# A change to a kernel

A Trainium2 kernel in raw Bass. Each change is traced through the code before it is run; then its result is given, and at the end why.

## The inputs

From the reference program:

~~~python
D_MODEL = 1024
BATCH = 1
SEQ = 1024
DEPTH = 2
GLA_HEADS = 4
GLA_DK = 32
GLA_DV = 64
GLA_RANK = 16
GLA_GATE_TEMP = 16.0
DIFF_HEADS = 4
DIFF_HD = 64
DIFF_DV = 2 * DIFF_HD
HGRN_HEADS = 4
HGRN_DK = 64
HGRN_DV = 64
CHUNK = 16
Q_BLOCK = 128
ROPE_THETA = 10000.0
EPS = 1e-6
F_FLOOR = 1e-30
GLA_W = GLA_HEADS * GLA_DV
DIFF_W = DIFF_HEADS * DIFF_DV
HGRN_W = HGRN_HEADS * HGRN_DV
MIX_W = GLA_W + DIFF_W + HGRN_W
IN_SIZES = (
    GLA_HEADS * GLA_DK, GLA_HEADS * GLA_DK, GLA_W, GLA_W, GLA_RANK, GLA_RANK,
    DIFF_HEADS * 2 * DIFF_HD, DIFF_HEADS * 2 * DIFF_HD, DIFF_W, DIFF_W,
    HGRN_HEADS * HGRN_DK, HGRN_HEADS * HGRN_DK, HGRN_HEADS * HGRN_DK, HGRN_W, HGRN_W,
)
IN_W = sum(IN_SIZES)
DEPTH_2 = 1
CHUNK_2 = 64
PLE_DIM = 256
D_MIX = D_MODEL
D_CONV = D_MIX // 2
D_LRU = D_MIX - D_CONV
CONV_HEADS = 8
LRU_HEADS = 8
LRU_HEAD_DIM = D_LRU // LRU_HEADS
CONV_WIDTH = 31
LRU_CONV_WIDTH = 4
LRU_C = 8.0
N_GROUPS = 4
EXPERTS_PER_GROUP = 8
TOP_K = 2
def setup_inputs(seed=0):
    out = dict(first_inputs(seed))
    for name, value in second_inputs(seed + 1).items():
        if name != "x":
            out[name + "_2"] = value
    return out
def setup_inputs(seed=0):
    import zlib
    import numpy as np
    out = dict(_drawn_inputs(seed))
    spreads = {}
    factors = {'conv_dw_b_2': 3.787,
     'conv_ln_g_2': 3.069,
     'conv_ln_b_2': 5.168,
     'lru_b_r_2': 46.23,
     'lru_b_i_2': 29.845,
     'b_group_2': 5.073,
     'b_expert_2': 5.536,
     'g_ple_2': 8.0,
     'g_ple_proj_2': 3.886}
    for name, (base, spread) in spreads.items():
        noise = np.random.default_rng([zlib.crc32(name.encode()), seed]).standard_normal(out[name].shape)
        drawn = base * np.exp(spread * noise) if base else spread * noise
        out[name] = __import__('jax').numpy.asarray(drawn.astype(out[name].dtype))
    for name, factor in factors.items():
        out[name] = (out[name] * factor).astype(out[name].dtype)
    return out
~~~

## The kernel

This version passes the check below. Parts that the changes do not touch are left out, as marked.

~~~python
from contextlib import ExitStack
import math
import numpy as np
import concourse.bass as bass
from concourse import mybir
F32 = mybir.dt.float32
I32 = mybir.dt.int32
U32 = mybir.dt.uint32
ALU = mybir.AluOpType
ACT = mybir.ActivationFunctionType
AX = mybir.AxisListType
P = 128
D = 1024
SEQ = 1024
DEPTH = 2
KT = D // P
TT = SEQ // P
HALF = 512
EPS = 1e-6
F_FLOOR = 1e-30
GLA_HEADS, GLA_DK, GLA_DV, GLA_RANK, GATE_TEMP = 4, 32, 64, 16, 16.0
# ... lines 22 to 26 left out
(GQ, GK, GV, GG, GAF, GAB, DQ, DK, DV, DG, HQ, HZF, HZB, HI, HG) = IN_OFF[:-1]
ROPE_THETA = 10000.0
C_PRE, C_BA, C_GLAN, C_HGRNN, C_LB, C_FLAG, C_DN, C_N = 0, 8, 10, 11, 12, 16, 17, 18
R_POST, R_LQ, R_LINIT, R_N = 0, 1024, 1280, 1282
S_LQ, S_LINIT, S_N = 0, 256, 258
K_ID, K_H, K_COS, K_SIN, K_LM, K_NH, K_EPS, K_N = 0, 128, 256, 1280, 2304, 3200, 3201, 3202
class Signal:
    def __init__(self, sem, keys):
        self.sem = sem
        self.order = {k: n + 1 for n, k in enumerate(keys)}
# ... lines 37 to 40 left out
class Chain:
    def __init__(self, eng, sem):
        self.eng, self.sem, self.n = eng, sem, 0
# ... lines 44 to 47 left out
    def wait(self, n=None):
# ... lines 49 to 55 left out
def turned_copies(nc, to, src):
    for j in range(4):
        other = 32 * (j ^ 1)
        last = nc.scalar.activation(to[32 * j:32 * j + 32], src[other:other + 32], ACT.Copy, scale=1.0 if j % 2 else -1.0)
    return last
def layer_front(nc, S, tag, x_tile, col, hT, K, wv_dram, rows, cols, vt, small, first_loads, params, roots):
    with ExitStack() as ctx:
        sb = lambda name, shape, dt=F32: ctx.enter_context(nc.sbuf_tensor(tag + name, shape, dt))
        xt = sb("lf_x", [P, 4, D])
        sq = sb("lf_sq", [P, D])
        xn = sb("lf_n", [P, 2, D])
        ss = sb("lf_ss", [P, TT])
        rstd = sb("lf_r", [P, TT])
        wv = sb("lf_wv", [P, KT, 512])
        junk = sb("lf_j", [P, 64])
        ps = ctx.enter_context(nc.psum_tensor(tag + "lf_ps", [P, 2, KT, P], F32))
        pv = [ctx.enter_context(nc.psum_tensor(tag + f"lf_pv{i}", [P, HALF], F32)) for i in range(2)]
        s_x = [S(f"lf_x{i}") for i in range(4)]
        s_wv = [S("lf_wv0"), S("lf_wv1")]
        s_sq, s_n, s_t, s_h, s_c, s_rs, s_p, s_v = (S("lf_sq"), S("lf_n"), S("lf_t"), S("lf_h"), S("lf_chain"), S("lf_rs"),
                                                    S("lf_p"), S("lf_v"))
        s_lr, s_le, s_lam = S("lf_lr"), S("lf_le"), S("lf_lam")
        ident, minus_half = K[:, K_ID:K_ID + P], K[:, K_NH:K_NH + 1]
        with nc.Block() as block:
# ... lines 80 to 106 left out
            def _(act):
                def value(t):
                    act.wait_ge(s_p, t + 1)
                    nc.scalar.activation(vt[:, t, :], pv[t % 2][:], ACT.Copy).then_inc(s_v, 1)
# ... lines 111 to 129 left out
            def _(dve):
# ... lines 131 to 153 left out
                nc.vector.tensor_scalar(small[:, 6:7], cols[:, C_DN:C_DN + 1], rows[:, S_LINIT + 1:S_LINIT + 2], None,
                                        ALU.mult).then_inc(s_lam, 1)
                dve.wait_ge(s_le, 1)
                nc.vector.tensor_tensor(small[:, 4:5], small[:, 3:4], small[:, 2:3], ALU.subtract).then_inc(s_lam, 1)
                dve.wait_ge(s_lam, 2)
                nc.vector.tensor_tensor(small[:, 5:6], small[:, 4:5], rows[:, S_LINIT:S_LINIT + 1],
                                        ALU.subtract).then_inc(s_lam, 1)
            @block.tensor
            def _(pe):
                if params:
                    pe.wait_ge(params[2], 48)
                def value(t):
                    pe.wait_ge(s_h, t + 1)
                    if t >= 2:
                        pe.wait_ge(s_v, t - 1)
                    for k in range(KT):
                        if t == 0 and k % 4 == 0:
                            pe.wait_ge(s_wv[k // 4], 16)
                        last = nc.tensor.matmul(pv[t % 2][:], hT[:, k, t * P:(t + 1) * P], wv[:, k, :],
                                                start=(k == 0), stop=(k == KT - 1))
                    last.then_inc(s_p, 1)
                for t in range(TT):
                    pe.wait_ge(s_n, t + 1)
                    if t >= 2:
                        pe.wait_ge(s_h, t - 1)
                    for k in range(KT):
                        last = nc.tensor.transpose(ps[:, t % 2, k, :], xn[:, t % 2, k * P:(k + 1) * P], ident)
                    last.then_inc(s_t, 1)
                    if t >= 2:
                        value(t - 2)
                value(TT - 2)
                value(TT - 1)
SCAN_LOADS = [("a0", GAF, 32), ("k0", GK, P), ("q0", GQ, P), ("v0", GV, P), ("v1", GV + P, P), ("g0", GG, P), ("g1", GG + P, P),
              ("G0", DG, P), ("q1", HQ, P), ("G1", DG + P, P), ("f1", HZF, P), ("b1", HZB, P),
              ("v2", HI, P), ("g2", HG, P), ("G2", DG + 2 * P, P), ("v3", HI + P, P), ("q2", HQ + P, P), ("G3", DG + 3 * P, P),
# ... lines 189 to 195 stand in the diff
    LEVELS = 7
    load_no = {name: i for i, (name, _, _) in enumerate(SCAN_LOADS)}
    width = {name: w for name, _, w in SCAN_LOADS}
    halves = lambda *names: [(n, f) for n in names for f in range(2)]
    singles = lambda *names: [[(n, f)] for n in names for f in range(2)]
    head = halves("a0", "f0", "b0", "k0", "q0")
# ... lines 202 to 210 left out
            banks += part
    bank_no = {b: i for i, b in enumerate(banks)}
    sb = lambda name, shape, dt=F32: ctx.enter_context(nc.sbuf_tensor(tag + name, shape, dt))
# ... lines 214 to 224 stand in the diff
    raw = sb("gs_raw", [P, 2, HALF])
    across = sb("gs_ra", [P, 2, HALF])
    lb = sb("gs_lb", [P, 8])
    sq, rt, ats = km[0], km[1], km[0]
    yo = T[:].rearrange("p a n -> p (a n)")
    pair = ctx.enter_context(nc.psum_tensor(tag + "gs_b", [P, 2, HALF], F32))
    pb = [pair[:, i] for i in range(2)]
    pg = [ctx.enter_context(nc.psum_tensor(tag + f"gs_p{i}", [P, 2, HALF], F32)) for i in range(3)]
# ... lines 233 to 279 left out
            o_used.wait(pe, (u, at[0]))
        else:
            n_root.wait(pe, (u, at[0]))
# ... lines 283 to 290 stand in the diff
            if i >= SCAN_RING:
                proj_done.wait(sp, (SCAN_LOADS[i - SCAN_RING][0], 1))
                sp.dma_start(wt[:, i % SCAN_RING, :, 0:w], w_in(l, off, w)).then_inc(s_w[i % SCAN_RING], 16)
    def gpsimd(pool):
        for u, vt_ in fin:
            y_done.wait(pool, (u, vt_))
            pool.dma_start(y_dram[units[u]["yt"][vt_]], yo).then_inc(s_yo, 16)
# ... lines 298 to 304 left out
    def tensor(pe):
        ident = K[:, K_ID:K_ID + P]
        def project(b, part=None):
# ... lines 308 to 312 left out
            if name in ("f0", "b0"):
                bank_read.wait(pe, ("a0", f))
# ... lines 315 to 317 left out
            else:
                n, w = load_no[name], width[name]
                pe.wait_ge(s_w[n % SCAN_RING], 16 * (n // SCAN_RING + 1))
# ... lines 321 to 356 left out
        def scores(u, v, g):
# ... lines 358 to 361 left out
            for i in range(4):
                at = (4 * f + i) * P
                rows = [((2 * hp + h) * dk, dk) for h in range(2)]
# ... lines 365 to 460 left out
    def scalar(act):
# ... lines 462 to 516 left out
        for u in range(NU):
            un = units[u]
            late = None
            for v in range(LEVELS + 1):
# ... lines 521 to 527 left out
                else:
                    B = 2 ** (v - 1)
# ... lines 530 to 567 left out
        last = nc.vector.tensor_tensor(half(yo, f), half(yo, f), half(rt[:], f), ALU.mult)
        if f == 1:
            last.then_inc(y_done.sem, 1)
    def vector(dve):
# ... lines 572 to 602 left out
        def step(u, v):
            B = 2 ** (v - 1)
            by_two = totals(u, v - 1).rearrange("p a (n r) -> p a n r", r=2)
            blocks = x[:].rearrange("p a (n r b) -> p a n r b", r=2, b=B)
            shape = [P, 2, SEQ // (2 * B), B]
# ... lines 608 to 629 left out
        def states(u):
# ... lines 631 to 639 left out
            for i in range(TT - 1):
                for d in range(2):
# ... lines 642 to 647 left out
                    for h in range(un["heads"]):
                        rr = slice(h * dk, (h + 1) * dk)
                        col = at * w + h * GLA_DV
# ... lines 651 to 683 left out
        def turned(n):
            h, w, f = n // 4, n // 2 % 2, n % 2
            cols_ = slice(f * HALF, (f + 1) * HALF)
            bank_read.wait(dve, turns[n])
            c.did(V.tensor_tensor(across[:, n % 2, :], across[:, n % 2, :], K[:, K_SIN + f * HALF:K_SIN + (f + 1) * HALF],
                                  ALU.mult))
            c.link(V.tensor_tensor(qk[:, h, w, cols_], raw[:, n % 2, :],
                                   K[:, K_COS + f * HALF:K_COS + (f + 1) * HALF], ALU.mult))
            V.tensor_tensor(qk[:, h, w, cols_], qk[:, h, w, cols_], across[:, n % 2, :], ALU.add).then_inc(s_rc, 1)
# ... lines 693 to 707 left out
    tail = dict(
# ... lines 709 to 730 left out
    last = fin[-1]
    return Scans(sync, gpsimd, tensor, scalar, vector, tail, lambda pe: norm_sum(pe, *last), lambda act: norm_root(act, *last),
                 norm_scale, scores_free, projection_free, turned_free, raw_free, weights_free, states_free, gates_free)
class Scans:
    def __init__(self, sync, gpsimd, tensor, scalar, vector, tail, norm_sum, norm_root, norm_scale, scores_free, projection_free,
                 turned_free, raw_free, weights_free, states_free, gates_free):
        self.sync, self.gpsimd, self.tensor, self.scalar, self.vector = sync, gpsimd, tensor, scalar, vector
        self.tail, self.norm_sum, self.norm_root, self.norm_scale = tail, norm_sum, norm_root, norm_scale
# ... lines 739 to 745 stand in the diff
    tail = scans.tail
    wqk = [tail["wqk"][:].rearrange("p a k n -> p (a k n)")[:, (1 - j) * KT * 256:(2 - j) * KT * 256].rearrange("p (k n) -> p k n", n=256)
           for j in range(2)]
    qk23 = tail["qk23"][:].rearrange("p (h w) n -> p h w n", w=2)
    raw, across = tail["raw"], tail["across"]
    st = sb("da_st", [P, N, 10])
    e = tail["e"][:].rearrange("p (a c) n -> p a c n", c=2)
    w = tail["w"]
    wT = tail["wT"].rearrange("p (a t n) -> p a t n", t=TT, n=P)
    y01 = tail["y01"].rearrange("p (h n) -> p h n", n=SEQ)
# ... lines 756 to 759 left out
    junk = sb("da_j", [P, P])
    yg = tail["yg"]
    post = tail["post"][:].rearrange("p a t n -> p (a t n)")
    xt, z = [wqk[j].rearrange("p k n -> p (k n)").rearrange("p (a n) -> p a n", a=2) for j in range(2)]
# ... lines 764 to 766 left out
    thirds = (*tail["scores"], tail["projected"][:].rearrange("p a n -> p (a n)"))
    ps_t, ps_o = tail["turned"][:, 0].rearrange("p (k n) -> p k n", n=P), tail["turned"][:, 1]
    s_s, s_m, s_e, s_w2, s_t2, s_wT, s_pv, s_y, s_yt, s_ye, s_c = (
# ... lines 770 to 772 left out
    s_pvr, s_oss, s_ors, s_pc = S("da_pvr"), S("da_oss"), S("da_ors"), S("da_pool")
    s_yg, s_post, s_wo = S("da_yg"), S("da_post"), [S(f"op_w{i}") for i in range(4)]
    s_x, s_out = [S("op_x0"), S("op_x1")], [S("op_o0"), S("op_o1")]
    next_ss = sb("op_ns", [P, TT])
    s_nq, s_nr = S("op_nq"), S("op_nr")
# ... lines 778 to 782 left out
    def product_at(g):
        n = g - (step_of[3, 0] + 7)
        return divmod(n, 2) if 0 <= n < 2 * TT else None
# ... lines 786 to 789 left out
    holds, spare = [], []
    scored_in, at = [None] * 3, (0, 1, 2)
    for g in range(END):
        if g:
            a, b, c = at
            at = (a, b, c) if g - 1 in PROJECT_AT or product_at(g - 1) or g >= N else (c, a, b)
        spare.append((at[2], scored_in[at[2]]))
        if g < N:
            holds.append([(i, scored_in[i]) for i in at[:2]])
            for c in range(2):
                scored_in[at[c]] = 2 * g + c + 1
# ... lines 801 to 806 stand in the diff
    turned_early = lambda g: 6 <= g < N and not heavy(g)
    def y_turned(g):
# ... lines 809 to 812 left out
    with nc.Block() as block:
        @block.sync
        def _(sp):
            scans.sync(sp)
            for j in range(2):
                for name in (("A2", "A3"), ("A1", "g3"))[j]:
                    scans.weights_free(sp, name)
                sp.dma_start(wqk[j], wqk_dram(j)).then_inc(s_wqk[j], 16)
            scans.states_free(sp)
            sp.dma_start(post, post_dram).then_inc(s_post, 16)
            scans.gates_free(sp)
            for n, kt in enumerate((0, 1, 6, 7)):
                sp.dma_start(yg[n], y_dram[kt]).then_inc(s_yg, 16)
            sp.wait_ge(s_pj, len(turns))
            for t in range(2):
# ... lines 828 to 840 stand in the diff
            scans.gpsimd(pool)
            c = Chain(pool, s_pc)
            def next_root(t):
                pool.wait_ge(s_nq, t + 1)
                rsqrt_of_mean(nc, c, roots[:, t:t + 1], next_ss[:, t:t + 1], D, K[:, K_NH:K_NH + 1]).then_inc(s_nr, 1)
            for g in range(END + 1):
                a = g - 4
                if 0 <= a < N:
# ... lines 849 to 860 left out
        def _(pe):
            scans.tensor(pe)
            def project(n):
# ... lines 864 to 871 left out
                if spare[g][1]:
                    pe.wait_ge(s_e, spare[g][1])
# ... lines 874 to 912 left out
            def scores(g, c):
# ... lines 914 to 920 left out
                if turned_early(g - 1) and c == 0:
                    pe.wait_ge(s_ye, g - 6)
                if g >= 2 and g - 2 in PROJECT_AT and c == 0:
                    pe.wait_ge(s_rw, PROJECT_AT[g - 2] + 1)
                if holds[g][c][1]:
                    pe.wait_ge(s_e, holds[g][c][1])
# ... lines 927 to 930 left out
                last.then_inc(s_s, 1)
            def turn_y(g):
                a = g - 6
                pe.wait_ge(s_y, a + 1)
                if turned_early(g):
                    if spare[g][1]:
                        pe.wait_ge(s_e, spare[g][1])
                else:
                    pe.wait_ge(s_wT, 2 * min(g - 1, N))
                if a:
                    pe.wait_ge(s_ye, a)
                nc.tensor.transpose(y_turned(g), y[:, a % 2, :], ident).then_inc(s_yt, 1)
            for g in range(END):
                if g < N:
                    scores(g, 0)
                    scores(g, 1)
                if g == NORM_AT:
                    scans.norm_sum(pe)
                if turned_early(g):
                    turn_y(g)
                if g in PROJECT_AT:
# ... lines 952 to 957 stand in the diff
                    if 3 <= g <= N + 2:
                        a = g - 3
                        ha = ATT_STEPS[a][0]
                        if part == 0:
                            pe.wait_ge(s_wT, 2 * a + 2)
                            if a:
                                pe.wait_ge(s_pvr, a)
                        for k in range(4 * part, 4 * part + 4):
                            last = nc.tensor.matmul(ps_o[:, 0:P], wT[:, a % 2, k, :], vt[:, k, ha * P:(ha + 1) * P],
                                                    start=(k == 0), stop=(k == TT - 1))
                        if part == 1:
# ... lines 969 to 974 stand in the diff
            def next_square(t):
                act.wait_ge(s_z2, t + 1)
                if t:
                    act.wait_ge(s_nq, t)
                nc.scalar.activation(across[:].rearrange("p a n -> p (a n)"), z[:, t % 2, :], ACT.Square,
                                     accum_out=next_ss[:, t:t + 1]).then_inc(s_nq, 1)
            def weights_out(a, part):
                act.wait_ge(s_t2, 2 * a + part + 1)
                if a >= 2 and part == 0:
                    act.wait_ge(s_pv, a - 1)
                nc.scalar.activation(wT[:, a % 2, 4 * part:4 * part + 4], ps_t, ACT.Copy).then_inc(s_wT, 1)
            def exponentials(g, c):
# ... lines 987 to 989 left out
                nc.scalar.activation(e[:, g % 2, c, :], score_in(g, c), ACT.Exp,
                                     bias=st[:, g, c:c + 1], scale=DIFF_HD ** -0.5,
                                     accum_out=st[:, g, 2 + c:3 + c]).then_inc(s_e, 1)
            def y_out(g):
# ... lines 994 to 1002 left out
                nc.scalar.activation(to, y_turned(g), ACT.Copy, scale=small[:, 6:7]).then_inc(s_ye, 1)
            for g in range(END):
# ... lines 1005 to 1023 left out
                if product_at(g):
                    t, f = product_at(g)
                    act.wait_ge(s_z, 2 * t + f + 1)
                    if t >= 2 and f == 0:
                        act.wait_ge(s_out[t % 2], 16 * (t // 2))
                    nc.scalar.activation(z[:, t % 2, f * HALF:(f + 1) * HALF], bank_in(g, f), ACT.Copy).then_inc(s_zc, 1)
                if heavy(g) and 2 <= g <= N + 1:
                    weights_out(g - 2, 1)
                if 6 <= g < N + 6 and not turned_early(g):
# ... lines 1033 to 1035 left out
                if product_at(g):
                    if 2 * t + f:
                        act.wait_ge(s_sq, 2 * t + f)
                    nc.scalar.activation(raw[:, 0, :], bank_in(g, f), ACT.Square, accum_out=ss[:, t, f:f + 1]).then_inc(s_sq, 1)
# ... lines 1040 to 1045 stand in the diff
            c_ = Chain(dve, s_c)
            def turned(n):
                h, wh, f = turns[n]
                cols = slice(f * HALF, (f + 1) * HALF)
                dve.wait_ge(s_rw, n + 1)
                c_.did(nc.vector.tensor_tensor(across[:, n % 2, :], across[:, n % 2, :],
                                               K[:, K_SIN + f * HALF:K_SIN + (f + 1) * HALF], ALU.mult))
                c_.link(nc.vector.tensor_tensor(qk23[:, h - 2, wh, cols], raw[:, n % 2, :],
                                                K[:, K_COS + f * HALF:K_COS + (f + 1) * HALF], ALU.mult))
                nc.vector.tensor_tensor(qk23[:, h - 2, wh, cols], qk23[:, h - 2, wh, cols], across[:, n % 2, :],
                                        ALU.add).then_inc(s_rc, 1)
            for g in range(END + 1):
                if 4 <= g <= N + 3:
                    a = g - 4
                    dve.wait_ge(s_pv, a + 1)
                    nc.vector.tensor_scalar(osb[:, a % 4, :], ps_o[:, 0:P], st[:, a, 4:5], None,
                                            ALU.mult).then_inc(s_pvr, 1)
                if g < N:
                    for c in range(2):
                        dve.wait_ge(s_s, 2 * g + c + 1)
# ... lines 1066 to 1068 left out
                if 1 <= g <= N:
                    a = g - 1
                    dve.wait_ge(s_e, 2 * a + 2)
# ... lines 1072 to 1074 left out
                    if a >= 2:
                        dve.wait_ge(s_t2, 2 * (a - 1))
# ... lines 1077 to 1082 left out
                if 4 <= g <= N + 3:
                    a = g - 4
                    dve.wait_ge(s_pvr, a + 1)
                    if a >= 1:
                        dve.wait_ge(s_oss, a)
                    nc.vector.tensor_tensor_reduce(junk[:], osb[:, a % 4, :], osb[:, a % 4, :], 1.0, 0.0,
                                                   ALU.mult, ALU.add, st[:, a, 6:7]).then_inc(s_oss, 1)
                if 5 <= g <= N + 4:
                    a = g - 5
                    ha, ia = ATT_STEPS[a]
                    dve.wait_ge(s_ors, a + 1)
                    if a >= 2:
# ... lines 1095 to 1100 stand in the diff
                    dve.wait_ge(s_rr, t + 1)
                    dve.wait_ge(s_zc, 2 * t + 2)
                    if t == 0:
                        dve.wait_ge(s_post, 16)
                    nc.vector.scalar_tensor_tensor(z[:, t % 2, :], z[:, t % 2, :], rstd[:, t:t + 1], post[:],
                                                   ALU.mult, ALU.mult).then_inc(s_z1, 1)
# ... lines 1107 to 1112 stand in the diff
    with ExitStack() as ctx:
        sb = lambda name, shape, dt=F32: ctx.enter_context(nc.sbuf_tensor(name, shape, dt))
        K = sb("consts", [P, K_N])
        s_k = ctx.enter_context(nc.semaphore("consts_in"))
        all_cols = sb("cols", [P, DEPTH, C_N])
        all_rows = sb("rows", [P, DEPTH, S_N])
        s_id = ctx.enter_context(nc.semaphore("identity_in"))
        def first_params(sp):
            sp.dma_start(K[:, K_NH:K_N], d["consts"][:, K_NH:K_N]).then_inc(s_id, 16)
            sp.dma_start(K[:, 0:K_H], d["consts"][:, 0:K_H]).then_inc(s_id, 16)
            sp.dma_start(all_cols[:], d["cols"].rearrange("o p n -> p o n")).then_inc(s_id, 16)
        def more_params(sp):
            for l in range(DEPTH):
                sp.dma_start(all_rows[:, l, :], d["rows"][l:l + 1, R_LQ:R_N].broadcast_to([P, S_N])).then_inc(s_k, 16)
# ... lines 1127 to 1163 stand in the diff
CONV_W, LRU_W, LRU_C = 31, 4, 8.0
N_GROUPS, PER_GROUP = 4, 8
N_EXP = N_GROUPS * PER_GROUP
# ... lines 1167 to 1185 left out
def mixer(nc, S, arena, x_tile, w_dram, wr_dram, w_out_dram, hT, K, K2, cols, params, roots, zero, clear_extra):
# ... lines 1187 to 1198 left out
    with ExitStack() as ctx:
        sb = lambda name, shape, dt=F32: ctx.enter_context(nc.sbuf_tensor(name, shape, dt))
# ... lines 1201 to 1213 left out
        wt = take(4, KT * P).rearrange("p a (k n) -> p a k n", n=P)
# ... lines 1215 to 1222 left out
        xt, xn = ria, xr
        w_out = arena[:, 0:KT * D]
# ... lines 1225 to 1228 left out
        s_w = [S(f"mx_w{i}") for i in range(4)]
        s_x = [S(f"mx_x{t}") for t in range(TT)]
# ... lines 1231 to 1267 left out
        with nc.Block() as block:
# ... lines 1269 to 1308 left out
            def _(pe):
                def turn(t):
                    normed(pe, t)
                    if t >= 2:
                        pe.wait_ge(h_ready, t - 1)
                    for k in range(KT):
                        last = nc.tensor.transpose(p_t[:, t % 2, k, :], xn[:, t % 4, k * P:(k + 1) * P], ident)
                    last.then_inc(x_turned, 1)
# ... lines 1317 to 1364 left out
            def _(act):
# ... lines 1366 to 1446 left out
                for j in tiles:
                    for w in range(2):
                        for f in range(2):
                            b = ("w", j, w, f)
                            gate_sum.wait(act, b)
                            col = (C2_BR, C2_BI)[w] + j
# ... lines 1453 to 1589 left out
class Programs:
    def __init__(self, sync, gpsimd, tensor, scalar, vector, embedded, embeds_stored):
        self.sync, self.gpsimd, self.tensor, self.scalar, self.vector = sync, gpsimd, tensor, scalar, vector
        self.embedded, self.embeds_stored = embedded, embeds_stored
def project_route(nc, S, ctx, first_half, second_half, embed_space, y_of, w_out, in_row, banks, x_tile, x3_dram, hf_dram, wr_dram, p_dram, w_ple, em_dram,
                  rows_dram, K, K2, R, idx, s_st, s_idx):
    sb = lambda name, shape, dt=F32: ctx.enter_context(nc.sbuf_tensor(name, shape, dt))
# ... lines 1597 to 1609 left out
    NX = 3
    xt = taker(first_half)(NX, D)
# ... lines 1612 to 1615 left out
    xn = take(2, D)
    hT = take(2, KT, P)
# ... lines 1618 to 1623 left out
    s_pe, s_wp, s_et, s_ec, s_e, s_esq, s_esc = (S("nr_pe"), S("nr_wp"), S("nr_et"), S("nr_ec"), S("nr_e"),
        S("nr_esq"), S("nr_esc"))
    s_eo = [S("nr_eo0"), S("nr_eo1")]
    p_op, ps, pl, pt = banks
    p_e = lambda t: pt[:].rearrange("p a n -> p (a n)") if t == TT - 1 else ps[:].rearrange("p k c -> p (k c)") if t % 2 else p_op[:]
    s_x, s_xo = [S(f"nr_x{i}") for i in range(NX)], [S(f"nr_xo{i}") for i in range(NX)]
    s_op, s_x3 = S("nr_op"), S("nr_x3")
    s_w, s_sq, s_rs, s_n, s_t, s_h, s_l, s_L, s_pc, s_c = (S("nr_w"), S("nr_sq"), S("nr_rs"), S("nr_n"), S("nr_t"),
# ... lines 1632 to 1645 left out
    NB, NK = N_SLOTS // P, 2 * TT
    past, in_block, which, at = take(NK, NB + 1), take(NK, NB), G("which", NK), G("at", NK)
# ... lines 1648 to 1658 left out
        for to, at in ((gain, R2_FFN), (bias, R2_B)):
# ... lines 1660 to 1725 left out
    def turn(pe, t):
        pe.wait_ge(s_n, t + 1)
        if t:
            pe.wait_ge(s_h, t)
        for k in range(KT):
            last = nc.tensor.transpose(ps[:, k, :], xn[:, t % 2, k * P:(k + 1) * P], K[:, K_ID:K_ID + P])
        last.then_inc(s_t, 1)
# ... lines 1733 to 1807 left out
    def turned(dve, t):
        dve.wait_ge(s_t, t + 1)
        if t >= 2:
            dve.wait_ge(s_l, t - 1)
        nc.vector.tensor_copy(hT[:, t % 2], ps[:]).then_inc(s_h, 1)
# ... lines 1813 to 1934 left out
class Ahead:
    PLACE, TILES, WEIGHT_AT, ROWS_AT = 2048, 2, 14, 12
    def __init__(self, S, arena, x_dram, w_gate, rows_dram):
        at = lambda place, n: arena[:, place * self.PLACE:place * self.PLACE + n]
        self.wg = at(self.WEIGHT_AT, KT * D).rearrange("p (k n) -> p k n", n=D)
        rest = at(self.ROWS_AT, 4 * D).rearrange("p (a n) -> p a n", n=D)
        self.xt, self.ple_gain, self.final_gain = [rest[:, 0], rest[:, 1]], rest[:, 2], rest[:, 3]
        self.s_w, self.s_x, self.s_rows = [S("fn_w0"), S("fn_w1")], [S(f"fn_x{i}") for i in range(self.TILES)], S("fn_rows")
        self.x_dram, self.w_gate, self.rows_dram = x_dram, w_gate, rows_dram
    def load(self, sp, place_free):
        for h in range(2):
            for p in range(2):
                place_free(self.WEIGHT_AT + 2 * h + p)
            sp.dma_start(self.wg[:, 4 * h:4 * h + 4], self.w_gate[:, 4 * h:4 * h + 4]).then_inc(self.s_w[h], 16)
        place_free(self.ROWS_AT)
        for t in range(self.TILES):
            sp.dma_start(self.xt[t], self.x_dram[t * P:(t + 1) * P, :]).then_inc(self.s_x[t], 16)
        place_free(self.ROWS_AT + 1)
        for to, at in ((self.ple_gain, R2_PLE), (self.final_gain, R2_FIN)):
            sp.dma_start(to, self.rows_dram[:, at:at + D].broadcast_to([P, D])).then_inc(self.s_rows, 16)
def experts(nc, S, arena, w1, w3, w2, hf_dram, y_slots, R, idx, K, K2, y_of, w_out, ahead, routing):
# ... lines 1956 to 1962 left out
    at = {key: i for i, key in enumerate(loads)}
    with ExitStack() as ctx:
        sb = lambda name, shape, dt=F32: ctx.enter_context(nc.sbuf_tensor(name, shape, dt))
# ... lines 1966 to 1993 left out
        with nc.Block() as block:
# ... lines 1995 to 2040 left out
            def _(pe):
# ... lines 2042 to 2051 left out
                def first(b):
# ... lines 2053 to 2072 left out
                def second(b):
# ... lines 2074 to 2141 left out
def extra_blocks(nc, S, arena, sems, w1, w3, w2, hf_dram, y_slots, idx, K, over):
    with ExitStack() as ctx:
        sb = lambda name, shape, dt=F32: ctx.enter_context(nc.sbuf_tensor(name, shape, dt))
# ... lines 2145 to 2156 left out
        col = sb("xb_i", [P, 1], I32)
# ... lines 2158 to 2163 left out
        s_w = [S("xb_w1"), S("xb_w3"), S("xb_w2")]
        s_i, s_t, s_r, s_h, s_a, s_m, s_y, s_e, s_o = (S("xb_i"), S("xb_t"), S("xb_r"), S("xb_h"),
                                                            S("xb_a"), S("xb_m"), S("xb_y"), S("xb_e"), S("xb_o"))
# ... lines 2167 to 2230 left out
def finish(nc, S, arena, ahead, x_dram, em_dram, y_dram, out_dram, rows_dram, R, K):
    NB = 4
    with ExitStack() as ctx:
        sb = lambda name, shape, dt=F32: ctx.enter_context(nc.sbuf_tensor(name, shape, dt))
# ... lines 2235 to 2244 left out
        wg, xt, em = ahead.wg, ahead.xt + [take(D) for _ in range(NB - 2)], take(NB, D)
        y = take(NB, 2, D)
        xn = take(2, D)
# ... lines 2248 to 2257 left out
        s_w = ahead.s_w
        two = lambda n: [S(f"fn_{n}0"), S(f"fn_{n}1")]
        s_x, s_o = ahead.s_x + [S(f"fn_x{i}") for i in range(2, NB)], two("o")
        s_y = [ctx.enter_context(nc.semaphore(f"fn_y{i}")) for i in range(NB)]
        s_e = [S(f"fn_e{i}") for i in range(NB)]
        (s_ad, s_sq, s_rs, s_n, s_t, s_r, s_g, s_sg, s_x5, s_f, s_c, s_pc) = (
            S("fn_" + n) for n in ("ad", "sq", "rs", "n", "t", "r", "g", "sg", "x5", "f", "c", "pc"))
# ... lines 2265 to 2270 left out
                def load(t):
                    if t >= NB:
                        sp.wait_ge(s_f, t - NB + 1)
                    if t >= len(ahead.xt):
                        sp.dma_start(xt[t % NB], x_dram[t * P:(t + 1) * P, :]).then_inc(s_x[t % NB], 16)
                    sp.dma_start(em[:, t % NB], em_dram[t * P:(t + 1) * P, :]).then_inc(s_e[t % NB], 16)
# ... lines 2277 to 2303 left out
                def turn(t):
                    pe.wait_ge(s_n, t + 1)
                    if t >= 2:
                        pe.wait_ge(s_r, t - 1)
                    for k in range(KT):
                        last = nc.tensor.transpose(p_t[t % 2][:, k, :], xn[:, t % 2, k * P:(k + 1) * P], ident)
                    last.then_inc(s_t, 1)
# ... lines 2311 to 2343 left out
                def turned(t):
                    act.wait_ge(s_t, t + 1)
                    if t >= 2:
                        act.wait_ge(s_g, t - 1)
                    nc.scalar.activation(xT[:, t % 2], p_t[t % 2][:], ACT.Copy).then_inc(s_r, 1)
# ... lines 2349 to 2389 left out
                def front(t):
                    x = xt[t % NB]
                    dve.wait_ge(s_x[t % NB], 16 * (t // NB + 1))
                    dve.wait_ge(s_y[t % NB], 32 * (t // NB + 1))
                    c.link(V.scalar_tensor_tensor(x, y[:, t % NB, 0], R["gates"][:, 0, t:t + 1], x, ALU.mult, ALU.add))
                    V.scalar_tensor_tensor(x, y[:, t % NB, 1], R["gates"][:, 1, t:t + 1], x, ALU.mult, ALU.add).then_inc(s_ad, 1)
                    dve.wait_ge(s_ad, t + 1)
                    root_ready.wait(dve, (0, t))
                    if t >= 2:
                        dve.wait_ge(s_t, t - 1)
                    V.scalar_tensor_tensor(xn[:, t % 2], x, rs[:, 0, t:t + 1], ahead.ple_gain,
                                           ALU.mult, ALU.mult).then_inc(s_n, 1)
# ... lines 2402 to 2438 left out
def second_block(nc, d, x_dram, roots, out):
# ... lines 2440 to 2444 left out
    with ExitStack() as ctx:
        sems = []
        def S(name):
            s = ctx.enter_context(nc.semaphore(name))
            sems.append(s)
            return s
        sb = lambda c, name, shape, dt=F32: c.enter_context(nc.sbuf_tensor(name, shape, dt))
        K2 = sb(ctx, "consts2", [P, K2_N])
        K = sb(ctx, "consts_b", [P, P + 1])
# ... lines 2454 to 2457 left out
        cols = sb(ctx, "cols2", [P, C2_N])
# ... lines 2459 to 2466 left out
        def S_early(name):
            early.append(nc.alloc_semaphore(name=name))
# ... lines 2469 to 2478 left out
        w_out = arena[:, 0:KT * D].rearrange("p (k n) -> p k n", n=D)
# ... lines 2480 to 2493 left out
        x_all = bass_stack(nc, d, roots)
# ... lines 2495 to 2504 left out
        B = 2 ** v
# ... lines 2506 to 2538 left out
    per_layer, rows, wa2 = [], [], []
# ... lines 2540 to 2569 left out
    given.update(w_in_2=one["w_in"], w_out_2=one["w_out"], w1=one["w1"], w3=one["w3"], w2=one["w2"], w_ple=one["w_ple"],
                 w_gate=one["w_ple_gate"], p_2=one["p"][0])
# ... lines 2572 to 2578 left out
~~~

## The check

Each version is built for the chip and then run in the instruction-level simulator with its race detector on. The run must end, and the outputs must be finite and agree with the reference within bounds. A version can fail by a data race, a semaphore race, a deadlock, NaN or inf, wrong values, a read of memory that it has not written, or a refusal by the build. The simulator fills memory that was never written with NaN and refuses most reads of bytes that still belong to an earlier tile.

## Change 1, to the kernel above

~~~diff
--- before.py
+++ after.py
@@ -189,7 +189,7 @@
               ("f2", HZF + P, P), ("b2", HZB + P, P), ("A0", DQ, P), ("A1", DK, P), ("A2", DQ + P, P), ("A3", DK + P, P),
               ("g3", HG + P, P)]
 SCAN_RING = 4
-def gated_scans(nc, S, ctx, tag, l, w_in, wa2, wt, s_w, hT, vt, gt, qk, y_dram, K, cols):
+def gated_scans(nc, S, ctx, tag, l, w_in, wa2, wt, s_w, hT, other, vt, gt, qk, y_dram, K, cols):
     units = (dict(nv=2, heads=4, dk=32, yt=(0, 1), vcol=0, v="v1"), dict(nv=1, heads=2, dk=64, yt=(6,), vcol=256, v="v2"),
              dict(nv=1, heads=2, dk=64, yt=(7,), vcol=384, v="v3"))
     NU = len(units)
@@ -214,11 +214,11 @@
     wa = sb("gs_wa", [P, 2 * P])
     q = sb("gs_q", [P, SEQ])
     fd = sb("gs_f", [P, 2, SEQ])
-    x = sb("gs_X", [P, 4, SEQ])
+    x = other[:, 0:4]
     T = sb("gs_T", [P, 2, HALF])
     G = sb("gs_G", [P, NU, 2, TT])
     km = [sb(f"gs_km{i}", [P, SEQ]) for i in range(2)]
-    At = sb("gs_A", [P, 4, SEQ])
+    At = other[:, 4:8]
     vs = sb("gs_v", [P, TT, 512])
     St = sb("gs_S", [P, 2, TT, GLA_DV])
     gate = sb("gs_g", [P, 2, SEQ])
@@ -283,8 +283,8 @@
     KF, QB, QF, KB = range(4)
     def crossed(x, rows, first, second, at, n, B):
         a0, count = rows
-        return bass.AP(x, a0 * 4 * SEQ + first * SEQ + at, [[4 * SEQ, count], [2 * B, n // (2 * B)],
-                                                           [(second - first) * SEQ + B, 2], [1, B]])
+        return bass.AP(other, a0 * KT * SEQ + first * SEQ + at, [[KT * SEQ, count], [2 * B, n // (2 * B)],
+                                                                [(second - first) * SEQ + B, 2], [1, B]])
     def sync(sp):
         sp.dma_start(wa[:], wa2(l)).then_inc(s_wa, 16)
         for i, (name, off, w) in enumerate(SCAN_LOADS):
@@ -739,7 +739,74 @@
         self.scores_free, self.projection_free, self.turned_free = scores_free, projection_free, turned_free
         self.raw_free, self.weights_free, self.states_free, self.gates_free = raw_free, weights_free, states_free, gates_free
 ATT_STEPS = [(h, i) for h in range(2) for i in range(TT)] + [(h, i) for i in range(TT) for h in range(2, 4)]
-def layer_attend(nc, S, ctx, tag, scans, wqk_dram, w_out, x_tile, x_out, hT, vt, gt, qk01, small, y_dram, post_dram, K, roots):
+class NextFront:
+    def __init__(self, nc, S, tag, hT, col, K, wv_dram, rows, cols, vt, small, first_loads, roots, x_tile, xt, xn, wv, ps, pv):
+        self.nc, self.hT, self.col, self.K, self.wv_dram, self.rows, self.cols = nc, hT, col, K, wv_dram, rows, cols
+        self.vt, self.small, self.first_loads, self.roots, self.x_tile = vt, small, first_loads, roots, x_tile
+        self.xt, self.xn, self.wv, self.ps, self.pv = xt, xn, wv, ps, pv
+        self.s_x = [S(f"nf_x{i}") for i in range(4)]
+        self.s_wv = [S("nf_wv0"), S("nf_wv1")]
+        self.s_n, self.s_t, self.s_h, self.s_p, self.s_v = S("nf_n"), S("nf_t"), S("nf_h"), S("nf_p"), S("nf_v")
+        self.s_lr, self.s_le, self.s_lam = S("nf_lr"), S("nf_le"), S("nf_lam")
+    def load_weights(self, sp):
+        for j in range(2):
+            h = slice(4 * j, 4 * j + 4)
+            sp.dma_start(self.wv[:, h, :], self.wv_dram[:, h, :]).then_inc(self.s_wv[j], 16)
+    def load_row(self, sp, t):
+        if t >= 4:
+            sp.wait_ge(self.s_n, t - 3)
+        sp.dma_start(self.xt[:, t % 4, :], self.x_tile(t)).then_inc(self.s_x[t % 4], 16)
+    def norm(self, dve, t):
+        dve.wait_ge(self.s_x[t % 4], 16 * (t // 4 + 1))
+        if t >= 2:
+            dve.wait_ge(self.s_t, t - 1)
+        self.nc.vector.tensor_scalar(self.xn[:, t % 2, :], self.xt[:, t % 4, :], self.roots[:, t:t + 1], None,
+                                     ALU.mult).then_inc(self.s_n, 1)
+    def turn(self, pe, t):
+        pe.wait_ge(self.s_n, t + 1)
+        if t >= 2:
+            pe.wait_ge(self.s_h, t - 1)
+        for k in range(KT):
+            last = self.nc.tensor.transpose(self.ps[t % 2][:, k * P:(k + 1) * P], self.xn[:, t % 2, k * P:(k + 1) * P],
+                                            self.K[:, K_ID:K_ID + P])
+        last.then_inc(self.s_t, 1)
+    def turned(self, dve, t):
+        dve.wait_ge(self.s_t, t + 1)
+        self.nc.vector.tensor_tensor(self.hT[:, :, t * P:(t + 1) * P], self.ps[t % 2].rearrange("p (k n) -> p k n", n=P),
+                                     self.col.unsqueeze(2).broadcast_to([P, KT, P]), ALU.mult).then_inc(self.s_h, 1)
+    def value(self, pe, t):
+        pe.wait_ge(self.s_h, t + 1)
+        if t >= 2:
+            pe.wait_ge(self.s_v, t - 1)
+        for k in range(KT):
+            if t == 0 and k % 4 == 0:
+                pe.wait_ge(self.s_wv[k // 4], 16)
+            last = self.nc.tensor.matmul(self.pv[t % 2], self.hT[:, k, t * P:(t + 1) * P], self.wv[:, k, :],
+                                         start=(k == 0), stop=(k == KT - 1))
+        last.then_inc(self.s_p, 1)
+    def value_out(self, act, t):
+        act.wait_ge(self.s_p, t + 1)
+        self.nc.scalar.activation(self.vt[:, t, :], self.pv[t % 2], ACT.Copy).then_inc(self.s_v, 1)
+    def lambda_exp(self, act):
+        act.wait_ge(self.s_lr, 2)
+        self.nc.scalar.activation(self.small[:, 2:4], self.small[:, 0:2], ACT.Exp).then_inc(self.s_le, 1)
+    def lambdas(self, dve, junk):
+        small, rows = self.small, self.rows
+        for j in range(2):
+            a = rows[:, S_LQ + 128 * j:S_LQ + 128 * j + 64]
+            b = rows[:, S_LQ + 128 * j + 64:S_LQ + 128 * j + 128]
+            if j:
+                dve.wait_ge(self.s_lr, 1)
+            self.nc.vector.tensor_tensor_reduce(junk[:, 0:64], a, b, 1.0, 0.0, ALU.mult, ALU.add,
+                                                small[:, j:j + 1]).then_inc(self.s_lr, 1)
+        self.nc.vector.tensor_scalar(small[:, 6:7], self.cols[:, C_DN:C_DN + 1], rows[:, S_LINIT + 1:S_LINIT + 2], None,
+                                     ALU.mult).then_inc(self.s_lam, 1)
+        dve.wait_ge(self.s_le, 1)
+        self.nc.vector.tensor_tensor(small[:, 4:5], small[:, 3:4], small[:, 2:3], ALU.subtract).then_inc(self.s_lam, 1)
+        dve.wait_ge(self.s_lam, 2)
+        self.nc.vector.tensor_tensor(small[:, 5:6], small[:, 4:5], rows[:, S_LINIT:S_LINIT + 1],
+                                     ALU.subtract).then_inc(self.s_lam, 1)
+def layer_attend(nc, S, ctx, tag, scans, wqk_dram, w_out, x_tile, x_out, hT, vt, gt, qk01, small, y_dram, post_dram, K, roots, front):
     N = len(ATT_STEPS)
     turns = [(h, w, f) for h in range(2, 4) for w in range(2) for f in range(2)]
     sb = lambda name, shape, dt=F32: ctx.enter_context(nc.sbuf_tensor(tag + name, shape, dt))
@@ -801,6 +868,10 @@
     assert {i for i, _ in spare[step_of[3, 0] + 7:]} == {spare[-1][0]}
     score_in = lambda g, c: thirds[holds[g][c][0]]
     bank_in = lambda g, f: thirds[spare[g][0]][:, f * HALF:(f + 1) * HALF]
+    if front:
+        front = front(gt[:].rearrange("p t n -> p (t n)").rearrange("p (t n) -> p t n", n=D), w,
+                      qk01[:].rearrange("p h w n -> p (h w n)").rearrange("p (k n) -> p k n", n=512),
+                      [thirds[i] for i in range(3) if i != spare[-1][0]], [tail["turned"][:, i] for i in range(2)])
     projected_at = {n: g for g, n in PROJECT_AT.items()}
     first_at = step_of[3, 0] + 7
     heavy = lambda g: g in PROJECT_AT or product_at(g) is not None or g >= N
@@ -828,13 +899,28 @@
                 sp.dma_start(xt[:, t, :], x_tile(t)).then_inc(s_x[t], 16)
             for j in range(4):
                 sp.dma_start(wo[:, 2 * j:2 * j + 2, :], w_out[:, 2 * j:2 * j + 2, :]).then_inc(s_wo[j], 16)
+            if front:
+                sp.wait_ge(s_s, 4 * TT)
+                front.load_weights(sp)
             for t in range(TT):
                 sp.wait_ge(s_z2, t + 1)
                 sp.dma_start(x_out(t), z[:, t % 2, :]).then_inc(s_out[t % 2], 16)
                 if t + 2 < TT:
                     sp.dma_start(xt[:, t % 2, :], x_tile(t + 2)).then_inc(s_x[t % 2], 16)
+                if front and t == 5:
+                    sp.wait_ge(s_y, N)
+                    for j in range(2):
+                        sp.wait_ge(s_out[j], 16 * 2)
+                    for n in range(4):
+                        front.load_row(sp, n)
+            if front:
+                for n in range(4, TT):
+                    sp.wait_ge(s_out[n % 2], 16 * (n // 2 + 1))
+                    front.load_row(sp, n)
             for j in range(2):
                 sp.wait_ge(s_out[j], 16 * TT // 2)
+            if front:
+                front.first_loads(sp)
             sp.wait_ge(s_post, 16)
         @block.gpsimd
         def _(pool):
@@ -952,6 +1038,10 @@
                     project(PROJECT_AT[g])
                 if product_at(g):
                     out_product(*product_at(g))
+                if front and product_at(g) == (TT - 1, 0):
+                    pe.wait_ge(s_e, 2 * N)
+                    front.turn(pe, 0)
+                    front.turn(pe, 1)
                 for part in range(2):
                     if 2 <= g <= N + 1:
                         turn_weights(g - 2, part)
@@ -969,6 +1059,14 @@
                             last.then_inc(s_pv, 1)
                 if 6 <= g < N + 6 and not turned_early(g):
                     turn_y(g)
+            if front:
+                pe.wait_ge(s_ye, N)
+                pe.wait_ge(s_wT, 2 * N)
+                pe.wait_ge(s_pvr, N)
+                for t in range(TT):
+                    front.value(pe, t)
+                    if t + 2 < TT:
+                        front.turn(pe, t + 2)
         @block.scalar
         def _(act):
             scans.scalar(act)
@@ -1040,6 +1138,10 @@
                     if t and f == 0:
                         next_square(t - 1)
             next_square(TT - 1)
+            if front:
+                for t in range(TT):
+                    front.value_out(act, t)
+                front.lambda_exp(act)
         @block.vector
         def _(dve):
             scans.vector(dve)
@@ -1095,6 +1197,16 @@
                         dve.wait_ge(s_yt, a - 1)
                     nc.vector.scalar_tensor_tensor(y[:, a % 2, :], osb[:, a % 4, :], st[:, a, 7:8],
                                                    gt[:, ia, ha * P:(ha + 1) * P], ALU.mult, ALU.mult).then_inc(s_y, 1)
+                if front and product_at(g) == (TT - 1, 0):
+                    dve.wait_ge(s_t2, 2 * N)
+                    for t in range(2):
+                        dve.wait_ge(s_nr, t + 1)
+                        front.norm(dve, t)
+                if front and product_at(g) == (TT - 1, 1):
+                    for t in range(2):
+                        front.turned(dve, t)
+                        dve.wait_ge(s_nr, t + 3)
+                        front.norm(dve, t + 2)
                 done = product_at(g - 1)
                 if done and done[1] == 1:
                     t = done[0]
@@ -1107,6 +1219,13 @@
                     dve.wait_ge(s_z1, t + 1)
                     dve.wait_ge(s_x[t % 2], 16 * (t // 2 + 1))
                     nc.vector.tensor_tensor(z[:, t % 2, :], z[:, t % 2, :], xt[:, t % 2, :], ALU.add).then_inc(s_z2, 1)
+            if front:
+                for t in range(2, TT):
+                    front.turned(dve, t)
+                    if t + 2 < TT:
+                        dve.wait_ge(s_nr, t + 3)
+                        front.norm(dve, t + 2)
+                front.lambdas(dve, junk)
 def bass_stack(nc, d, roots):
     x_all = nc.dram_tensor("x_layers", [DEPTH + 1, SEQ, D], F32, kind="Internal").ap()
     y_dram = nc.dram_tensor("mixed", [KT, P, SEQ], F32, kind="Internal").ap()
@@ -1127,37 +1246,46 @@
             sp.dma_start(K[:, K_H:K_NH], d["consts"][:, K_H:K_NH]).then_inc(s_k, 16)
         def w_in(l, off, width):
             return d["w_in"][l, :, off:off + width].rearrange("(k p) n -> p k n", p=P)
+        sides = [sb(f"side{l}", [P, KT, SEQ]) for l in range(2)]
+        smalls = [sb(f"small{l}", [P, 16]) for l in range(DEPTH)]
+        vt, gt = sb("da_v", [P, TT, 512]), sb("da_g", [P, TT, 512])
+        qk01 = sb("da_qk01", [P, 2, 2, SEQ])
+        wt = sb("gs_w", [P, SCAN_RING, KT, P])
+        x_in = d["x"].rearrange("b s d -> (b s) d")
+        x_of = lambda n: (lambda t: (x_all[n] if n else x_in)[t * P:(t + 1) * P, :])
+        tags = ["uv"[l] + "_" for l in range(DEPTH)]
+        sems = [[] for l in range(DEPTH)]
+        def semaphore(l, name):
+            sems[l].append(nc.alloc_semaphore(name=tags[l] + name))
+            return sems[l][-1]
+        s_w = [[semaphore(l, f"gs_w{i}") for i in range(SCAN_RING)] for l in range(DEPTH)]
+        def first_loads(l):
+            def load(sp):
+                for i, (name, off, w) in enumerate(SCAN_LOADS[:SCAN_RING]):
+                    sp.dma_start(wt[:, i, :, 0:w], w_in(l, off, w)).then_inc(s_w[l][i], 16)
+            return load
         for l in range(DEPTH):
-            sems, tag = [], "uv"[l] + "_"
-            def S(name):
-                sems.append(nc.alloc_semaphore(name=tag + name))
-                return sems[-1]
-            with ExitStack() as lctx:
-                sb = lambda name, shape, dt=F32: lctx.enter_context(nc.sbuf_tensor(tag + name, shape, dt))
-                hT = sb("hT", [P, KT, SEQ])
+            tag = tags[l]
+            S = lambda name, l=l: semaphore(l, name)
+            hT, other = sides[l % 2], sides[1 - l % 2]
+            def front_of(n):
+                cols, rows = all_cols[:, n], all_rows[:, n]
+                return lambda *at: NextFront(nc, S, tags[n], sides[n % 2], cols[:, C_PRE:C_PRE + 8], K, w_in(n, DV, 512),
+                                             rows, cols, vt, smalls[n], first_loads(n), roots[:, n - 1], x_of(n), *at)
+            with ExitStack() as sctx:
                 cols, rows = all_cols[:, l], all_rows[:, l]
-                small = sb("da_small", [P, 16])
-                vt = sb("da_v", [P, TT, 512])
-                gt = sb("da_g", [P, TT, 512])
-                qk01 = sb("da_qk01", [P, 2, 2, SEQ])
-                x_in = d["x"].rearrange("b s d -> (b s) d")
-                x_of = lambda n: (lambda t: (x_all[n] if n else x_in)[t * P:(t + 1) * P, :])
-                with ExitStack() as sctx:
-                    wt = sctx.enter_context(nc.sbuf_tensor(tag + "gs_w", [P, SCAN_RING, KT, P], F32))
-                    s_w = [S(f"gs_w{i}") for i in range(SCAN_RING)]
-                    def first_loads(sp):
-                        for i, (name, off, w) in enumerate(SCAN_LOADS[:SCAN_RING]):
-                            sp.dma_start(wt[:, i, :, 0:w], w_in(l, off, w)).then_inc(s_w[i], 16)
-                    layer_front(nc, S, tag, x_of(l), cols[:, C_PRE:C_PRE + 8], hT, K, w_in(l, DV, 512), rows, cols, vt, small, first_loads,
-                                (first_params, more_params, s_id, s_k) if l == 0 else None, roots[:, l - 1] if l else None)
-                    scans = gated_scans(nc, S, sctx, tag, l, w_in, lambda l: d["wa2"][l], wt, s_w, hT,
-                                        vt, gt, qk01, y_dram, K, cols)
-                    layer_attend(nc, S, sctx, tag, scans, lambda j: w_in(l, (DQ, DK)[j] + 256, 256),
-                                 d["w_out"][l].rearrange("(k p) n -> p k n", p=P), x_of(l), x_of(l + 1),
-                                 hT, vt, gt, qk01, small, y_dram, d["rows"][l:l + 1, R_POST:R_POST + D].broadcast_to([P, D]), K, roots[:, l])
-                nc.all_engine_barrier()
-                nc.clear_and_free_semaphores(sems)
-                nc.all_engine_barrier()
+                if l == 0:
+                    layer_front(nc, S, tag, x_of(l), cols[:, C_PRE:C_PRE + 8], hT, K, w_in(l, DV, 512), rows, cols, vt, smalls[l],
+                                first_loads(l), (first_params, more_params, s_id, s_k), None)
+                scans = gated_scans(nc, S, sctx, tag, l, w_in, lambda l: d["wa2"][l], wt, s_w[l], hT, other,
+                                    vt, gt, qk01, y_dram, K, cols)
+                layer_attend(nc, S, sctx, tag, scans, lambda j: w_in(l, (DQ, DK)[j] + 256, 256),
+                             d["w_out"][l].rearrange("(k p) n -> p k n", p=P), x_of(l), x_of(l + 1),
+                             hT, vt, gt, qk01, smalls[l], y_dram, d["rows"][l:l + 1, R_POST:R_POST + D].broadcast_to([P, D]), K, roots[:, l],
+                             front_of(l + 1) if l + 1 < DEPTH else None)
+            nc.all_engine_barrier()
+            nc.clear_and_free_semaphores(sems[l])
+            nc.all_engine_barrier()
         return x_all
 D_CONV = 512
 CT = D_CONV // P
~~~

### Trace

1. The diff, hunk by hunk.
 - `gated_scans` takes `other`. `x` becomes `other[:, 0:4]` and `At` becomes `other[:, 4:8]`. `crossed` builds on `other` with row `KT*SEQ`.
 - `NextFront` is new: 14 `nf_` semaphores, with norm, transpose, value and lambda work for the next layer.
 - `layer_attend` maps it: xt on `gt`, xn on `w`, wv on `qk01`, ps on the two non-spare thirds, pv on `turned`.
 - SP: weight loads, row loads, then `front.first_loads(sp)`.
 - PE: `turn(0)`, `turn(1)` at product (7,0), the rest after the loop. ACT: `value_out` and `lambda_exp` at the end. DVE: `norm` and `turned` at the last two product steps, the rest after.
 - `bass_stack`: `sides`, `smalls`, `vt`, `gt`, `qk01`, `wt` and both layers' `s_w` are allocated outside the layer loop; `layer_front` runs only for layer 0.

2. `crossed`. A row of `other` is 8*1024 elements, so `a0 * KT * SEQ + first * SEQ + at` lands in planes 0 to 3, which is `x`; its plane constants `KF, QB, QF, KB` are 0 to 3. A call with `At` would need an offset of 4*SEQ; the calls are left out, but the plane names index `x`. Partition step `KT*SEQ` is exactly one row, as the Trainium skill's SBUF page requires of dim 0.

3. Space. `hT`, `x`, `At` were 32+16+16 KiB; two sides are 64 KiB. `vt`, `gt`, `qk01`, `wt` are unchanged. Growth at the attend peak is one `small`, 64 bytes. Several attend buffers are in omitted lines, so the total cannot be formed.

4. Step numbers. `ATT_STEPS` has 32 entries, (3,0) at index 17, so `first_at` is 24. Product (t,f) is at g = 24+2t+f: (7,0) at 38, (7,1) at 39.

5. `qk01` as wv: SP does `sp.wait_ge(s_s, 4 * TT)`, 32, which is two scores for each of the 16 steps of heads 0 and 1. Later scores use `qk23`. Closed.

6. `gt` as xt: the last gate read is y for a=31 at g=36, and SP waits `s_y` at N=32 before row 0. Row 4 reuses slot 0 behind `self.s_n, t - 3` = 1. Closed.

7. DRAM rows: could `s_out[0] >= 32` be filled by increments from row 4's store? ACT refills z for t=4 only after `act.wait_ge(s_out[t % 2], 16 * (t // 2))` = 32, so row 4's store is not in flight before rows 0 and 2 are complete. Rows 4 to 7 wait 48, 48, 64, 64 likewise. Closed.

8. Deadlock around g=38. DVE `norm(0)` needs `s_t2` 64 (PE done by g=33), `s_nr` 1 and row 0. Row 0 needs `s_z2` 6, made by DVE at g=36. PE `turn(0)` comes after product (7,0), and needs `s_n` 1. DVE's z work for t=6 follows norm(1) and no norm(0) or norm(1) wait depends on it. At g=39 DVE needs `s_t` 1, 2 and `s_nr` 3, 4; ACT squares rows 2 and 3 at g=30 and 32. The calls of `next_root` on the pool queue are left out. Nothing printed closes a cycle.

9. `hT` of the next layer is `sides[1]`, layer 0's `other`, holding the 4096-wide scan buffers that attention apparently reuses as `e` and `qk23`; the `tail` dict is omitted. DVE has seen `s_s` at 64, and `s_t2` at 64 follows every weight made from `e`. First write is `turned(0)` at g=39, after both. Closed on the printed waits.

10. PSUM. ps banks: `pe.wait_ge(s_e, 2 * N)` covers the last score reads. pv banks: `s_ye`, `s_wT` and `s_pvr` at their finals before `value(0)`. Alternation waits `s_v` t-1 and `s_h` t-1. `vt` is overwritten only after `s_p`, behind every PV matmul in PE order; the Trainium skill's TensorE page states matmuls complete in program order. Closed.

11. Lambdas: `s_lr` 1 then 2, `s_le` 1, `s_lam` 2 before the third op. Layer 1 has its own `small`. `nf_` semaphores live in `sems[0]`; `s_w[1]` lives in `sems[1]` and survives the first clear with 16 each. The loads at `i >= SCAN_RING` then reach 32 and up. Closed.

12. `first_loads` writes `wt` slots 0 to 3 at the end of layer 0's SP program. What does attention keep there? `tail["wqk"]` is viewed as `"p a k n -> p (a k n)"`. Its loads wait for A2 and A3 (load numbers 22, 23, slots 2, 3), then A1 and g3 (21, 24, slots 1, 0). That matches `wqk[0]` = columns 2048:4096 and `wqk[1]` = 0:2048 of `wt`. Then `xt, z = [wqk[j]...]` puts `z[:, 0]` in slot 0 and `z[:, 1]` in slot 1, 1024 elements each.

13. Who still reads z when the loads go out? SP has waited `s_z2` 8 and `s_out[0]`, `s_out[1]` at 64, so stores and the DVE adds (xt reads too) are finished. ACT also reads z in `next_square`: `nc.scalar.activation(..., z[:, t % 2, :], ACT.Square, ...).then_inc(s_nq, 1)`.
 Row 6 is squared at g=38, before ACT copies (7,1), whose `s_zc` 16 leads to `s_z2` 8: ordered.
 Row 7 is squared by `next_square(TT - 1)` after the loop, gated only by `s_z2` 8 and `s_nq` 7. It reads all of slot 1.

14. Does any SP wait imply `s_nq` 8? `load_row(7)` waits `s_n` 4, which is norm(3), needing `s_nr` 4 only. `s_out[1]` 64 comes from the store of row 7, which starts on `s_z2` 8 just as the square does. The store and the square are siblings. `first_loads` contains no wait, and `s_post` comes after it. `norm(7)` does need `s_nr` 8, but SP never waits for `s_n` 8. So the DMA of `k0` into `wt[:, 1, :, 0:128]`, the full slot, is unordered with ACT's read of `z[:, 1]`. Formerly the all-engine barrier between the layers separated them; this move removed that cover.

15. Weighing. Most new aliases are guarded. The slot 1 write against the row 7 square has no semaphore path on any schedule. Likely timing lets the square finish before the store's completion, so values might even be right, but the race detector judges order. Forecast: a data race in SBUF between the early weight load and ACT's last square.

Verdict before the run: it fails with a data race (chance of passing: 7 in 100).

### Result

The version failed with a data race.

~~~text
RaceCondition: Single-core race (core 0)
WRITE(gs_w) without proper synchronization with prior op READ(gs_w) which is Activation instruction #401, but this WRITE is only synchronized with Activation instructions through #400. The current op is SDMA packets on HWDGE queue of SP (qSPDynamicHW) engines 0,1,2,3,4,5,6,7,8,9,10,11,12,13,14,15 (#80 on engine 0).
Prior Instruction I-4967 : ACT Activation wait:S[u_op_nq]>=7 out=[dt.float32@u_gs_ra_set:[[1024, 128], [1, 1024]], dt.float32@u_op_ns_set+7:[[8, 128], [1, 1]]] in=[dt.float32@gs_w_set+1024:[[4096, 128], [1, 1024]], 0, 1, 0] func=ActivationFunctionType.Square  update:S[u_op_nq]++1
Current Instruction I-509 :  SP DMACopy out=[dt.float32@gs_w_set+1024:[[4096, 128], [128, 8], [1, 128]]] in=[dt.float32@in_w_in_set+4227200:[[4128, 128], [528384, 8], [1, 128]]] queue=qSPDynamicHW mode=Copy oob_is_err=True cce_op=AluOpType.bypass single_packet=False ant_dge_precooked=True  update:S[v_gs_w1]+=16
~~~

## Trying a fix

Steps 13 and 14 found this fault: `v_gs_w1` is the `k0` load into slot 1, and Activation #401, waiting `u_op_nq` at 7, is the row 7 square. SP needs `s_nq` at `TT` before `first_loads`, which covers both z slots and leaves the square ungated.

~~~diff
--- before.py
+++ after.py
@@ -921,4 +921,5 @@
                 sp.wait_ge(s_out[j], 16 * TT // 2)
             if front:
+                sp.wait_ge(s_nq, TT)
                 front.first_loads(sp)
             sp.wait_ge(s_post, 16)
~~~

The eighth `s_nq` increment rides on the row 7 square, so the load into slot 1 then follows its read. That square waits only for `s_z2` at 8 and `s_nq` at 7, and comes before `value_out` on ACT, so no cycle arises. No space or semaphore is added. The remaining risk is a later race that this one hid, likely around the `s_w[1]` loads crossing the first layer's barrier and clear, or in layer 1's use of left-out buffers. Chance of passing: 84 in 100.

The patched version passed the check.

The run confirms that the added wait removes the race and that no further race, deadlock or wrong value follows; the patched version was not run on a chip. The patch cures the fault. It gives up only the overlap of the four ring loads with the last square. Only the `k0` load into slot 1 needs the order, so the wait could stand just before that load, inside `first_loads`, where it would leave the `a0` load free and still hold the loads behind it on SP (not run).

## Why change 1 failed

The deciding rule, from the code and the message: the completion of an engine's read must reach the queue that overwrites its bytes, directly or through something ordered after it. The add that gives the reader its start signal, and a store that starts on the same signal, do not stand in for it.

In the version before the change `nc.all_engine_barrier()` stood between the square and the next layer's `first_loads`.

On a chip nothing orders the pair in the failing version either, since engines synchronise only through semaphores. A late ACT would put weights into row 7's sum of squares, though the store's latency makes this unlikely (not run).

The trace in hindsight. Steps 12 to 14 decided it, and they hold, as do the load numbers 21 to 24 with slots 1, 2, 3, 0 and the product steps 38 and 39.

Step 8 left the calls of `next_root` open, and steps 3 and 9 rested on omitted allocations and the omitted `tail` dict. The pass of the patched version settles that the build has room and that these places raise neither a deadlock nor a reported race in the simulator. Step 15's remark on likely timing is a guess, not run. No second fault showed.

To carry over. When loads move ahead of a barrier into a reused buffer, list every reader of the old contents on every engine and check that the issuing queue waits for each one's completion or for something ordered after it; waiting for a store of the same data does not cover another reader that starts on the same signal.
